# A change to a kernel

A Trainium2 kernel in Tile. Each change is traced through the code before it is run; then its result is given, and at the end why.

## The inputs

From the reference program:

~~~python
D_MODEL = 2048
BATCH = 1
SEQ = 256
DEPTH = 1
CHUNK = 64
D_MIX = D_MODEL
D_MLSTM = D_MIX // 2
MLSTM_HEADS = 4
MLSTM_HEAD_DIM = D_MLSTM // MLSTM_HEADS
D_RGLRU = D_MIX - D_MLSTM
RG_BLOCKS = 8
RG_BLOCK_DIM = D_RGLRU // RG_BLOCKS
CONV_WIDTH = 4
RG_C = 8.0
D_FF = 5632
FFN_WEIGHT = 0.5
ALPHA = float((2 * DEPTH) ** 0.25)
BETA = float((8 * DEPTH) ** -0.25)
LN_EPS = 1e-5
N_SUBLAYERS = 3
IN_COLS = 4 * D_MLSTM + 2 * MLSTM_HEADS + 2 * D_RGLRU
kernel_name = "hybrid_mlstm_rglru_macaron_block"
_drawn_inputs = setup_inputs
def setup_inputs(seed: int = 0) -> dict:
    key = jax.random.key(seed)
    ks = jax.random.split(key, 24)
    nrm = jax.random.normal
    f32 = jnp.float32
    x = nrm(ks[0], (BATCH, SEQ, D_MODEL), f32)
    c = nrm(ks[1], (BATCH, D_MODEL), f32)
    w_ada = nrm(ks[2], (DEPTH, D_MODEL, N_SUBLAYERS * 3 * D_MODEL), f32) * D_MODEL ** -0.5
    b_ada = 0.01 * nrm(ks[3], (DEPTH, N_SUBLAYERS * 3 * D_MODEL), f32)
    ffn1_w13 = nrm(ks[4], (DEPTH, D_MODEL, 2 * D_FF), f32) * D_MODEL ** -0.5
    ffn1_w2 = nrm(ks[5], (DEPTH, D_FF, D_MODEL), f32) * (D_FF ** -0.5 * BETA)
    w_in = nrm(ks[6], (DEPTH, D_MODEL, IN_COLS), f32) * D_MODEL ** -0.5
    f_start = 4 * D_MLSTM + MLSTM_HEADS
    b_in = 0.01 * nrm(ks[7], (DEPTH, IN_COLS), f32)
    b_in = b_in.at[:, f_start:f_start + MLSTM_HEADS].add(
        jnp.linspace(3.0, 6.0, MLSTM_HEADS, dtype=f32))
    mlstm_norm_g = 1.0 + 0.02 * nrm(ks[8], (DEPTH, MLSTM_HEADS, MLSTM_HEAD_DIM), f32)
    rg_conv_w = nrm(ks[9], (DEPTH, CONV_WIDTH, D_RGLRU), f32) * CONV_WIDTH ** -0.5
    rg_conv_b = 0.01 * nrm(ks[10], (DEPTH, D_RGLRU), f32)
    rg_wa = nrm(ks[11], (DEPTH, RG_BLOCKS, RG_BLOCK_DIM, RG_BLOCK_DIM), f32) * RG_BLOCK_DIM ** -0.5
    rg_ba = 0.01 * nrm(ks[12], (DEPTH, D_RGLRU), f32)
    rg_wx = nrm(ks[13], (DEPTH, RG_BLOCKS, RG_BLOCK_DIM, RG_BLOCK_DIM), f32) * RG_BLOCK_DIM ** -0.5
    rg_bx = 0.01 * nrm(ks[14], (DEPTH, D_RGLRU), f32)
    a_pow = jax.random.uniform(ks[15], (DEPTH, D_RGLRU), f32, 0.9, 0.999)
    p = a_pow ** (1.0 / RG_C)
    rg_lambda = jnp.log(p) - jnp.log1p(-p)
    w_out = nrm(ks[16], (DEPTH, D_MIX, D_MODEL), f32) * (D_MIX ** -0.5 * BETA)
    ffn2_w13 = nrm(ks[17], (DEPTH, D_MODEL, 2 * D_FF), f32) * D_MODEL ** -0.5
    ffn2_w2 = nrm(ks[18], (DEPTH, D_FF, D_MODEL), f32) * (D_FF ** -0.5 * BETA)
    ln_g = 1.0 + 0.02 * nrm(ks[19], (DEPTH, N_SUBLAYERS, D_MODEL), f32)
    ln_b = 0.01 * nrm(ks[20], (DEPTH, N_SUBLAYERS, D_MODEL), f32)
    return {"x": x, "c": c, "w_ada": w_ada, "b_ada": b_ada,
            "ffn1_w13": ffn1_w13, "ffn1_w2": ffn1_w2,
            "w_in": w_in, "b_in": b_in, "mlstm_norm_g": mlstm_norm_g,
            "rg_conv_w": rg_conv_w, "rg_conv_b": rg_conv_b,
            "rg_wa": rg_wa, "rg_ba": rg_ba, "rg_wx": rg_wx, "rg_bx": rg_bx,
            "rg_lambda": rg_lambda, "w_out": w_out,
            "ffn2_w13": ffn2_w13, "ffn2_w2": ffn2_w2,
            "ln_g": ln_g, "ln_b": ln_b}
def setup_inputs(seed=0):
    import zlib
    import numpy as np
    out = dict(_drawn_inputs(seed))
    spreads = {}
    factors = {'b_ada': 4.294,
     'mlstm_norm_g': 8.0,
     'rg_conv_b': 8.0,
     'rg_ba': 8.0,
     'rg_bx': 8.0,
     'ln_b': 2.912}
    for name, (base, spread) in spreads.items():
        noise = np.random.default_rng([zlib.crc32(name.encode()), seed]).standard_normal(out[name].shape)
        drawn = base * np.exp(spread * noise) if base else spread * noise
        out[name] = __import__('jax').numpy.asarray(drawn.astype(out[name].dtype))
    for name, factor in factors.items():
        out[name] = (out[name] * factor).astype(out[name].dtype)
    return out
~~~

## The kernel

This version passes the check below. Parts that the changes do not touch are left out, as marked.

~~~python
from contextlib import ExitStack, contextmanager
from itertools import chain
import numpy as np
import concourse.bass as bass
import concourse.tile as tile
from concourse import mybir
from concourse._compat import with_exitstack
from concourse.masks import make_identity
F32 = mybir.dt.float32
F32R = mybir.dt.float32r
AF = mybir.ActivationFunctionType
ALU = mybir.AluOpType
P = 128
D = 2048
S = 256
KT = D // P
NT = S // P
DFF = 5632
NFF = DFF // P
H = 4
DH = 256
CW = 4
RG_C = 8.0
ALPHA = float(2.0 ** 0.25)
EPS = 1e-5
GRP = 8
STAGES = (2, 3, 3, 4, 4)
RAMP = 24
EARLY = (0, 1, 2)
RAMP_RATE = (1.0, 0.67, 0.89, 0.67, 0.6)
FFN1_RATE = 0.6
MIX_RATE = 0.55
FFN2_RATE = 0.3
MOD_ACT = (3, 2)
SLOT = 2176
AFF = 1536
NORM_DVE = 1024
@with_exitstack
def block_kernel(ctx: ExitStack, tc: tile.TileContext, a: dict, out: bass.AP):
    nc = tc.nc
    cst = ctx.enter_context(tc.tile_pool(name="cst", bufs=1))
    big = ctx.enter_context(tc.tile_pool(name="big", bufs=1))
    wp = ctx.enter_context(tc.tile_pool(name="wp", bufs=1))
    psp = ctx.enter_context(tc.tile_pool(name="psp", bufs=8, space=bass.MemoryType.PSUM))
    sm = ctx.enter_context(tc.tile_pool(name="sm", bufs=4))
    ph = ctx.enter_context(tc.tile_pool(name="ph", bufs=1))
    def slot(name, dtype=F32):
        return ph.tile([P, SLOT], dtype, tag="slot", bufs=6, name=name)
    def spare():
        return [slot(w, F32R)[:, 0:2048] for w in ("sh", "sl")]
    def bank(name):
        return psp.tile([P, 512], F32, tag="ps", name=name)
    def raw_tile(name):
        return wp.tile([P, 2048], F32, tag="raw", bufs=4, name=name)
    credit = [0.0, 0.0]
    fine = [False]
    def load(src, name, into=None):
        tick()
        raw = raw_tile("r" + name)
        nc.sync.dma_start(raw, src)
        return raw, name, into
    def split(tile, act, low):
        raw, name, into = tile
        hi, lo = into() if into else [wp.tile([P, 2048], F32R, tag=w, bufs=3, name=w[0] + name) for w in ("hi", "lo")]
        step = 512 if fine[0] else 2048
        cols = [slice(c, c + step) for c in range(0, 2048, step)]
        for w in cols:
            act.copy(cut(hi, w), like(raw[:, w], hi))
        for w in cols:
            low.tensor_sub(cut(lo, w), like(raw[:, w], lo), cut(hi, w).bitcast(F32))
        return hi, lo
    def load_w(src, name, into=None):
        return split(load(src, name, into), nc.scalar, nc.vector)
    def cut(t, w):
        return t[:, w] if len(t.shape) == 2 else t[:, w.start // P:w.stop // P, :]
    def like(ap, t):
        return ap if len(t.shape) == 2 else ap.rearrange("p (a b) -> p a b", b=P)
    class Pinned:
        def __init__(self, engine):
            self.engine = engine
            self.last = None
        def __getattr__(self, op):
            def issue(*args, **kw):
                self.last = getattr(self.engine, op)(*args, **kw)
                tc.keep_in_program_order(self.last)
                return self.last
            return issue
    V, A, G, T = (Pinned(e) for e in (nc.vector, nc.scalar, nc.gpsimd, nc.tensor))
    @contextmanager
    def behind():
        with ExitStack() as stack:
            for e in (V, A, G):
                stack.enter_context(tc.issue_after(e.last.ins))
            yield
    ident = cst.tile([P, P], F32, name="ident")
    make_identity(nc, ident)
    mhalf = cst.tile([P, 1], F32, name="mhalf")
    nc.gpsimd.memset(mhalf, -0.5)
    def rows_of(ps, col):
        for k in range(4):
            nc.tensor.matmul(ps[:, k * P:(k + 1) * P], col[:, k:k + 1].to_broadcast([P, P]), ident,
                             start=True, stop=True)
    scb = big.tile([P, D], F32, name="scb")
    sc = cst.tile([P, KT], F32, name="sc")
    nc.scalar.dma_start(sc, a["c"])
    nc.scalar.activation(sc, sc, AF.Silu)
    for n in range(4):
        ps = bank(f"pc{n}")
        rows_of(ps, sc[:, 4 * n:4 * n + 4])
        nc.scalar.copy(scb[:, n * 512:(n + 1) * 512], ps)
    x = big.tile([P, NT, D], F32, name="x")
    u2 = big.tile([P, KT, 2, S], F32R, name="u2")
    uh, ul = u2[:, :, 0, :], u2[:, :, 1, :]
    badac = cst.tile([P, 3, 3, KT], F32, name="badac")
    adac = cst.tile([P, 3, 3, KT], F32, name="adac")
    modc = adac[:, :, 0:2, :]
    gate = big.tile([P, D], F32, name="gate")
    todo = list(enumerate(_ada_tiles()))
    def ada_tile():
        i, (s, j, kt) = todo.pop(0)
        raw = raw_tile(f"ada{i}")
        nc.sync.dma_start(raw, a["w_ada"][i])
        nc.vector.tensor_tensor_reduce(raw, raw, scb, 1.0, badac[:, s, j, kt:kt + 1], ALU.mult, ALU.add,
                                       adac[:, s, j, kt:kt + 1])
    def ada_until(s, j, kt):
        while any(key == (s, j, kt) for _, key in todo):
            ada_tile()
    def tick():
        credit[0] += credit[1]
        while todo and credit[0] >= 1.0:
            credit[0] -= 1.0
            ada_tile()
    def gate_rows(s, weight):
        for n in range(4):
            ps = bank(f"adag{s}{n}")
            rows_of(ps, adac[:, s, 2, 4 * n:4 * n + 4])
            nc.scalar.mul(gate[:, n * 512:(n + 1) * 512], ps, weight)
    def rstd_of(var, name):
        v = sm.tile([P, 1], F32, tag="ve", name="ve" + name)
        nc.gpsimd.tensor_scalar_add(v, var, EPS)
        r = sm.tile([P, 1], F32, tag="rs", name="rs" + name)
        nc.gpsimd.tensor_tensor(r, v, mhalf, op=ALU.pow)
        return r
    def stats_of(src, name):
        st = sm.tile([P, 4, 6], F32, tag="st", name="st" + name)
        for n in range(4):
            nc.vector.bn_stats(st[:, n, :], src[:, n * 512:(n + 1) * 512])
        return st
    def aggr(st, name):
        mv = sm.tile([P, 2], F32, tag="mv", name="mv" + name)
        nc.vector.bn_aggr(mv, st.rearrange("p a b -> p (a b)"))
        return mv, rstd_of(mv[:, 1:2], name)
    def moments(st, nm):
        mv, r = aggr(st, nm)
        b = sm.tile([P, 1], F32, tag="nb", name="nb" + nm)
        nc.scalar.mul(b, mv[:, 0:1], -1.0)
        nc.scalar.activation(b, b, AF.Copy, scale=r)
        return mv, r, b
    def normed(st, t, n, nm, on_vector=0):
        mv, r, b = moments(st, nm)
        for k in range(0, D, 512):
            c = slice(k, k + 512)
            if k < on_vector:
                nc.vector.tensor_scalar(n[:, c], x[:, t, c], mv[:, 0:1], r, op0=ALU.subtract, op1=ALU.mult)
            else:
                nc.scalar.activation(n[:, c], x[:, t, c], AF.Identity, bias=b, scale=r)
    def modulate(s, ns, k0, k):
        for kt in range(k0, k0 + k, 2):
            w = min(2, k0 + k - kt)
            ps = bank(f"tu{s}_{kt}")
            for j in range(w):
                for t in range(NT):
                    nc.tensor.transpose(ps[:, j * S + t * P:j * S + (t + 1) * P],
                                        ns[t][:, (kt + j) * P:(kt + j + 1) * P], ident)
            u = sm.tile([P, 2, S], F32, tag="u", bufs=2, name=f"u{s}_{kt}")
            for j in range(w):
                nc.scalar.activation(u[:, j, :], ps[:, j * S:(j + 1) * S], AF.Identity,
                                     bias=modc[:, s, 0, kt + j:kt + j + 1],
                                     scale=modc[:, s, 1, kt + j:kt + j + 1])
            nc.scalar.copy(uh[:, kt:kt + w, :], u[:, 0:w, :])
            nc.vector.tensor_sub(ul[:, kt:kt + w, :], u[:, 0:w, :], uh[:, kt:kt + w, :].bitcast(F32))
    def ln_rows(s):
        gb = []
        for w in ("ln_g", "ln_b"):
            r = raw_tile(f"{w}{s}")
            nc.sync.dma_start(r, a[w][s:s + 1, :].to_broadcast([P, D]))
            gb.append(r)
        return gb
    def stat_w(ps, hl, w0=0, k0=0, k=KT, first=True, last=True):
        hi, lo = hl
        for j in range(k):
            w = slice(w0 + j * P, w0 + (j + 1) * P)
            st = first and j == 0
            sp = last and j == k - 1
            nc.tensor.matmul(ps, hi[:, w], uh[:, k0 + j, :], start=st, stop=False)
            nc.tensor.matmul(ps, hi[:, w], ul[:, k0 + j, :], start=False, stop=False)
            nc.tensor.matmul(ps, lo[:, w], uh[:, k0 + j, :], start=False, stop=sp)
    def stat_u(ps, hl):
        hi, lo = hl
        for k in range(KT):
            w = slice(k * P, (k + 1) * P)
            nc.tensor.matmul(ps, hi[:, w], u2[:, k].rearrange("p w b -> p (w b)"), start=k == 0, stop=False)
            nc.tensor.matmul(ps[:, 0:S], lo[:, w], uh[:, k, :], start=False, stop=k == KT - 1)
    def mov_t(ps, hl, acth, actl, k0, t, first, last):
        hi, lo = hl
        tk = slice(t * P, (t + 1) * P)
        for j in range(4):
            w = slice(j * 512, (j + 1) * 512)
            o = like(ps, hi)
            nc.tensor.matmul(o, acth[:, k0 + j, tk], cut(hi, w), start=first and j == 0, stop=False)
            nc.tensor.matmul(o, acth[:, k0 + j, tk], cut(lo, w), start=False, stop=False)
            mm = nc.tensor.matmul(o, actl[:, k0 + j, tk], cut(hi, w), start=False, stop=last and j == 3)
        return mm
    pend = []
    def later(tiles, work):
        pend.append([tiles, work])
    def tile_done(mm):
        for p in pend:
            p[0] -= 1
        while pend and pend[0][0] <= 0:
            with tc.issue_after(mm.ins):
                pend.pop(0)[1]()
    def flush():
        while pend:
            pend.pop(0)[1]()
    def mov_w(pss, hl, acth, actl, k0, first, last):
        for t in range(NT):
            mm = mov_t(pss[t], hl, acth, actl, k0, t, first, last)
        tile_done(mm)
    def half(t):
        return lambda: [u[:, :, t * P:(t + 1) * P] for u in (uh, ul)]
    def rows(k):
        return lambda: [u2[:, i:i + 4].rearrange("p a w b -> p (a w b)") for i in (k, k + 4)]
    def residual(s, t, n, y, sts):
        c = slice(n * 512, (n + 1) * 512)
        g = sm.tile([P, 512], F32, tag="gy", bufs=2, name=f"gy{s}{t}{n}")
        nc.vector.tensor_mul(g, y, gate[:, c])
        (nc.gpsimd if sts else nc.vector).tensor_add(x[:, t, c], x[:, t, c], g)
        if sts:
            nc.vector.bn_stats(sts[t][:, n, :], x[:, t, c])
    def scale_x():
        for t in range(NT):
            A.mul(x[:, t, :], x[:, t, :], ALPHA)
    def rstd_in_order(var, nm, sign=1.0):
        v = sm.tile([P, 1], F32, tag="ve", name="ve" + nm)
        G.tensor_scalar(v, var, sign, EPS, op0=ALU.mult, op1=ALU.add)
        r = sm.tile([P, 1], F32, tag="rs", name="rs" + nm)
        G.tensor_tensor(r, v, mhalf, op=ALU.pow)
        return r
    def boundary(s, ps, hls, order, mm, sts, following):
# ... lines 251 to 256 left out
        if following:
            late = [k for k in range(4) if k not in ready]
            fw.update((k, load(tiles[k], f"{nm}{k}")) for k in late)
            sbt = sm.tile([P, 2], F32, tag="sb", bufs=1, name=f"sb{s}")
            sb, sbs = sbt[:, 0:1], sbt[:, 1:2]
        def products(t):
            for n in order[t]:
                if (t, n) not in ps:
                    ps[t, n] = bank(f"tl{s}{t}{n}")
                mm(ps[t, n], t, n)
        def take(t, n):
            gy = sm.tile([P, 512], F32, tag="gy", bufs=2, name=f"gy{s}{t}{n}")
            V.tensor_mul(gy, ps[t, n], gate[:, cs[n]])
            yield
            V.tensor_add(x[:, t, cs[n]], x[:, t, cs[n]], gy)
            yield
            V.bn_stats(sts[t][:, n, :], x[:, t, cs[n]])
            yield
        def norm(t):
            mv = sm.tile([P, 2], F32, tag="mv", name=f"mvp{s}{t}")
            V.bn_aggr(mv, sts[t].rearrange("p a b -> p (a b)"))
            r = rstd_in_order(mv[:, 1:2], f"p{s}{t}")
            sq = sm.tile([P, 2, 4], F32, tag="sq", bufs=2, name=f"sq{s}{t}")
            for c in cs:
                V.scalar_tensor_tensor(x[:, t, c], x[:, t, c], mv[:, 0:1], g[:, c], op0=ALU.subtract, op1=ALU.mult)
                yield
            for n, c in enumerate(cs):
                if following:
                    V.scalar_tensor_tensor(x[:, t, c], x[:, t, c], r, b[:, c], op0=ALU.mult, op1=ALU.add,
                                           accum_out=sq[:, 0, n:n + 1])
                    junk = sm.tile([P, 512], F32, tag="u", bufs=2, name=f"junk{s}{t}{n}")
                    A.activation(junk, x[:, t, c], AF.Square, bias=sbs, scale=D ** -0.5,
                                 accum_out=sq[:, 1, n:n + 1])
                else:
                    V.scalar_tensor_tensor(x[:, t, c], x[:, t, c], r, b[:, c], op0=ALU.mult, op1=ALU.add)
                    nc.sync.dma_start(out[t * P:(t + 1) * P, c], x[:, t, c])
                yield
            if following:
                tot = sm.tile([P, 4], F32, tag="tot", bufs=2, name=f"tot{s}{t}")
                V.tensor_reduce(tot[:, 0:2], sq, op=ALU.add, axis=mybir.AxisListType.X)
                V.tensor_scalar(tot[:, 2:3], tot[:, 0:1], 1.0 / D, sb, op0=ALU.mult, op1=ALU.add)
                V.scalar_tensor_tensor(tot[:, 3:4], tot[:, 2:3], tot[:, 2:3], tot[:, 1:2], op0=ALU.mult,
                                       op1=ALU.subtract)
                r = rstd_in_order(tot[:, 3:4], f"n{s}{t}", -1.0)
                nm_ = sm.tile([P, 2], F32, tag="nb", name=f"nbn{s}{t}")
                A.activation(nm_[:, 0:1], tot[:, 2:3], AF.Identity, bias=sb, scale=-1.0)
                A.activation(nm_[:, 1:2], nm_[:, 0:1], AF.Copy, scale=r)
                mrb[t] = nm_[:, 0:1], r, nm_[:, 1:2]
                yield
        def n_of(t, n, k):
            m, r, nb = mrb[t]
            if k == 0:
                V.tensor_scalar(n[:, cs[k]], x[:, t, cs[k]], m, r, op0=ALU.add, op1=ALU.mult)
            else:
                A.activation(n[:, cs[k]], x[:, t, cs[k]], AF.Identity, bias=nb, scale=r)
        def turned(t, n, k):
            pt = bank(f"tu{s}{t}_{k}")
            for j in range(4):
                T.transpose(pt[:, j * P:(j + 1) * P], n[:, (4 * k + j) * P:(4 * k + j + 1) * P], ident)
            return pt
        def u_of(t, pt, k, u=None):
            whole = u is not None
            if not whole:
                u = sm.tile([P, 4, P], F32, tag="u", bufs=2, name=f"u{s}{t}_{k}")
            for j in range(4):
                h, m = (modc[:, s + 1, i, 4 * k + j:4 * k + j + 1] for i in range(2))
                A.activation(u[:, j, :], pt[:, j * P:(j + 1) * P], AF.Identity, bias=h, scale=m)
            if not whole:
                split_u(t, u, k)
        def split_u(t, u, k):
            tk = slice(t * P, (t + 1) * P)
            A.copy(uh[:, 4 * k:4 * k + 4, tk], u)
            V.tensor_sub(ul[:, 4 * k:4 * k + 4, tk], u, uh[:, 4 * k:4 * k + 4, tk].bitcast(F32))
        def whole_t(ps, raw, u, last):
            for j in range(4):
                nc.tensor.matmul(ps, u[:, j, :], raw[:, cs[j]], start=False, stop=last and j == 3)
        def takes(t, ns):
            for n in ns:
                yield from take(t, n)
        def run(steps, m=100):
            for _ in range(m):
                if next(steps, steps) is steps:
                    return
        mrb, pss = {}, []
# ... lines 341 to 367 left out
        pt = {}
        pt[0] = turned(0, n0, 0)
        pt[1] = turned(0, n0, 1)
        def first(k):
            if k in late:
                whole_t(ps0, fw[k][0], un[k], k == 3)
            else:
                mov_t(ps0, fw[k], uh, ul, k * 4, 0, k == 0, k == 3)
        for k in range(4):
            run(other, 4)
            u_of(0, pt[k], k, un.get(k))
            if k < 2:
                n_of(0, n0, k + 2)
            if k:
                first(k - 1)
            if k < 2:
                pt[k + 2] = turned(0, n0, k + 2)
        run(other)
        n_of(1, n1, 0)
        n_of(1, n1, 1)
        pt[0] = turned(1, n1, 0)
        first(3)
        pt[1] = turned(1, n1, 1)
        rest = list(late)
        for k in range(4):
            u_of(1, pt[k], k)
            if k < 2:
                n_of(1, n1, k + 2)
# ... lines 396 to 400 left out
            if k < 2:
                pt[k + 2] = turned(1, n1, k + 2)
        for k in late:
            split_u(0, un[k], k)
        mov_t(ps1, fw[3], uh, ul, 12, 1, False, True)
        fine[0] = False
        nxt.append(pss)
    def new_stats(s):
        return [sm.tile([P, 4, 6], F32, tag="sts", bufs=2, name=f"sts{s}{t}") for t in range(NT)]
    def ffn(s, w13, w2, start, following=None):
        yacc = [slot(f"yacc{t}")[:, 0:D] for t in range(NT)]
        groups = [list(range(g, min(g + GRP, NFF))) for g in range(0, NFF, GRP)]
        hts = {}
        evac = []
        b0 = RAMP // 4 if start else 0
        sts = new_stats(s)
        def new_h(gi):
            hts[gi] = [slot(f"{w}{gi}", F32R)[:, 0:GRP * S].rearrange("p (a b) -> p a b", a=GRP) for w in ("hth", "htl")]
        def rows_block(b, pg=None):
            i = 8 * (b - b0)
            if pg is None:
                pg = [bank(f"fg{s}{b}{t}") for t in range(NT)]
                for k in range(4):
                    mov_w(pg, load_w(w13[i + k], f"fg{s}_{b}{k}"), uh, ul, k * 4, k == 0, k == 3)
            pv = [bank(f"fv{s}{b}{t}") for t in range(NT)]
            for k in range(4):
                mov_w(pv, load_w(w13[i + 4 + k], f"fv{s}_{b}{k}"), uh, ul, k * 4, k == 0, k == 3)
            if 4 * b // GRP not in hts:
                new_h(4 * b // GRP)
            gated(b, pg, pv)
        def gated(b, g, v):
            hth, htl = hts[4 * b // GRP]
            i = 4 * b % GRP
            sgs = []
            for t in range(NT):
                sg = sm.tile([P, 512], F32, tag="u", bufs=2, name=f"sg{s}{b}{t}")
                nc.scalar.activation(sg, g[t], AF.Silu)
                nc.vector.tensor_mul(sg, sg, v[t])
                sgs.append(sg)
            def turn():
                for t in range(NT):
                    tk = slice(t * P, (t + 1) * P)
                    ps = bank(f"th{b}{t}")
                    for j in range(4):
                        nc.tensor.transpose(ps[:, j * P:(j + 1) * P], sgs[t][:, j * P:(j + 1) * P], ident)
                    ps = ps.rearrange("p (a b) -> p a b", a=4)
                    nc.scalar.copy(hth[:, i:i + 4, tk], ps)
                    nc.vector.tensor_sub(htl[:, i:i + 4, tk], ps, hth[:, i:i + 4, tk].bitcast(F32))
            later(2, turn)
        units = RAMP // 2
        room = [r[:, 512 * i:512 * (i + 1)] for r in (*yacc, gate) for i in range(4)]
        room += [x[:, i // 4, 512 * (i % 4):512 * (i % 4 + 1)] for i in range(8)]
        part = [None, None] + [room[2 * i:2 * i + 2] for i in range(units - 2)]
        def ramp(ns):
            kept = {}
            n_w = k0 = 0
            ns, rest = ns()
            for st, k in enumerate(STAGES):
                credit[:] = 0.0, RAMP_RATE[st]
                first, last = st == 0, st == len(STAGES) - 1
                if last:
                    new_h(0)
                    new_h(1)
                held = {}
                hls = {}
                def tile_of(i):
                    nonlocal n_w
                    if i not in hls:
                        hls[i] = load_w(a["w13_r"][n_w], f"ra{n_w}")
                        n_w += 1
                    return hls[i]
                def banks(q):
                    if q < 2:
                        if first:
                            kept[q] = [bank(f"kp{q}{t}") for t in range(NT)]
                        return kept[q]
                    return [bank(f"rp{st}_{q}{t}") for t in range(NT)]
                def products(q, pss, j0, nj):
                    a0, a1 = j0 == 0, j0 + nj == k
                    if q in kept:
                        a0, a1 = a0 and first, a1 and last
                    for j in range(j0, j0 + nj):
                        tile_of((q * k + j) // 4)
                    for t in range(NT):
                        tk = slice(t * P, (t + 1) * P)
                        for j in range(j0, j0 + nj):
                            hi, lo = tile_of((q * k + j) // 4)
                            w = slice((q * k + j) % 4 * 512, (q * k + j) % 4 * 512 + 512)
                            nc.tensor.matmul(pss[t], uh[:, k0 + j, tk], hi[:, w], start=a0 and j == j0, stop=False)
                            nc.tensor.matmul(pss[t], uh[:, k0 + j, tk], lo[:, w], start=False, stop=False)
                            mm = nc.tensor.matmul(pss[t], ul[:, k0 + j, tk], hi[:, w], start=False,
                                                  stop=a1 and j == j0 + nj - 1)
                    return mm
                if first:
                    ada_until(0, 1, 0)
                    fine[0] = True
                    tile_of(0)
                    fine[0] = False
# ... lines 499 to 504 left out
                    ada_until(0, 1, 1)
                    modulate(0, ns, 1, 1)
                for q in range(units):
                    if q == units - 2 and not last:
                        k1 = k0 + k
                        ada_until(0, 1, k1 + STAGES[st + 1] - 1)
                        modulate(0, ns, k1, STAGES[st + 1])
                    if q in held:
                        pss = held[q]
                        mm = products(q, pss, 1, k - 1)
                    else:
                        pss = banks(q)
                        mm = products(q, pss, 0, k)
                    tile_done(mm)
                    if q not in kept:
                        for ps, p in zip(pss, part[q]):
                            if first:
                                nc.scalar.copy(p, ps)
                            else:
                                nc.vector.tensor_add(p, p, ps)
                    if last and q % 2 and q < 8:
                        gated(q // 2, *(kept.get(i) or part[i] for i in (q - 1, q)))
                k0 += k
        def g1(gi):
            grp = groups[gi]
            if start and gi == 2:
                new_h(gi)
                gated(4, part[8], part[9])
                later(4, lambda: (gated(5, part[10], part[11]), fetch()))
                return
            for b in range(grp[0] // 4, grp[-1] // 4 + 1):
                if b or start:
                    rows_block(b)
        def fetch():
            if True:
                with tc.issue_after(evac[-1].ins):
                    nc.scalar.dma_start(bq, a["b_s"])
                    nc.scalar.dma_start(rgp, a["rgp"])
                for t in range(NT):
                    nc.scalar.dma_start(x[:, t, :], a["x"][t * P:(t + 1) * P, :])
                scale_x()
        def g2(gi):
            grp = groups[gi]
            hth, htl = hts[gi]
            nk = len(grp) // 4
            for n in range(4):
                c = slice(n * 512, (n + 1) * 512)
                pss = [bank(f"py{gi}_{n}_{t}") for t in range(NT)]
                for k in range(nk):
                    kg = grp[0] // 4 + k
                    mov_w(pss, load_w(w2[kg * 4 + n], f"w2{s}_{kg}_{n}"), hth, htl, k * 4,
                          k == 0, k == nk - 1)
                for t in range(NT):
                    if gi == 0:
                        evac.append(nc.scalar.copy(yacc[t][:, c], pss[t]))
                    else:
                        nc.vector.tensor_add(yacc[t][:, c], yacc[t][:, c], pss[t])
        ps_last = {}
        def g2_kept(gi):
            hth, htl = hts[gi]
            for n in range(4):
                for t in range(NT):
                    ps_last[t, n] = bank(f"tl{s}{t}{n}")
                for k in range(2):
                    hl = load_w(w2[(2 * gi + k) * 4 + n], f"w2{s}_{2 * gi + k}_{n}")
                    mov_w([ps_last[t, n] for t in range(NT)], hl, hth, htl, k * 4, k == 0, False)
        done = 0
        if start is not None:
            ramp(start)
            credit[:] = 0.0, FFN1_RATE
            done = 2
            g2(0)
            flush()
        else:
            pg = nxt.pop()
            credit[:] = -2.0, FFN2_RATE
            rows_block(0, pg)
        for gi in range(done, len(groups)):
            g1(gi)
            if gi == 2 and not start:
                scale_x()
            if gi == len(groups) - 2:
                ada_until(s, 2, KT - 1)
                gate_rows(s, 0.5)
            if gi == len(groups) - 1:
                g2_kept(gi - 1)
            elif gi:
                g2(gi - 1)
                if gi == len(groups) - 2:
                    credit[:] = 0.0, 0.0
                    for t in range(NT):
                        for n in range(4):
                            residual(s, t, n, yacc[t][:, n * 512:(n + 1) * 512], None)
        if following:
            ada_until(s + 1, 1, KT - 1)
        hth, htl = hts[len(groups) - 1]
        credit[:] = 0.0, 0.0
        fine[0] = True
        hls = [load_w(w2[(NFF // 4 - 1) * 4 + n], f"w2{s}l{n}", (spare, half(0), half(1), None)[n]) for n in range(4)]
        boundary(s, ps_last, hls, ((0, 1, 2, 3), (3, 0, 1, 2)),
                 lambda ps, t, n: mov_t(ps, hls[n], hth, htl, 0, t, False, True), sts, following)
    def log1p_exp_neg(dst, src, z, q):
        nc.vector.scalar_tensor_tensor(z, src, -1.0, src, op0=ALU.mult, op1=ALU.max)
        nc.scalar.activation(z, z, AF.Exp, scale=-1.0)
        nc.vector.tensor_scalar_add(q, z, 2.0)
        nc.vector.reciprocal(q, q)
        nc.vector.tensor_mul(z, z, q)
        nc.vector.tensor_mul(q, z, z)
        nc.vector.tensor_scalar_mul(dst, q, 1.0 / 17)
        for k in (15, 13, 11, 9, 7, 5, 3):
            nc.vector.scalar_tensor_tensor(dst, dst, 1.0 / k, q, op0=ALU.add, op1=ALU.mult)
        nc.vector.scalar_tensor_tensor(dst, dst, 1.0, z, op0=ALU.add, op1=ALU.mult)
        nc.vector.tensor_scalar_mul(dst, dst, 2.0)
    bq = cst.tile([P, 33], F32, name="bq")
    rgp = cst.tile([P, 8, 8], F32, name="rgp")
    spt = cst.tile([P, 5, 8], F32, name="spt")
    sp8, nsp8 = spt[:, 0, :], spt[:, 1, :]
    def softplus_lambda():
        lam = rgp[:, 7, :]
        log1p_exp_neg(sp8, lam, spt[:, 2, :], spt[:, 3, :])
        nc.vector.tensor_scalar(spt[:, 4, :], lam, -1.0, 0.0, op0=ALU.mult, op1=ALU.max)
        nc.vector.tensor_add(sp8, sp8, spt[:, 4, :])
        nc.vector.tensor_scalar_mul(sp8, sp8, RG_C)
        nc.vector.tensor_scalar_mul(nsp8, sp8, -1.0)
    def mixer(following):
        s = 1
        def v8(tile):
            return tile[:, 0:8 * S].rearrange("p (a b) -> p a b", a=8)
        def causal():
            nc.gpsimd.memset(msk, 0.0)
            nc.gpsimd.affine_select(out=msk, in_=msk, compare_op=ALU.is_ge, fill=-1e30, base=0,
                                    pattern=[[1, S]], channel_multiplier=-1)
        def proj(i0, n, dst, after=None):
            for i in range(n):
                ps = bank(f"pj{i0 + i}")
                stat_u(ps, load_w(a["w_s"][i0 + i], f"s{i0 + i}"))
                nc.scalar.activation(dst[:, i, -S:], ps[:, 0:S], AF.Identity, bias=bq[:, i0 + i:i0 + i + 1])
                nc.vector.tensor_add(dst[:, i, -S:], dst[:, i, -S:], ps[:, S:])
                if after and i in after:
                    after[i]()
        def brow(src, c, name):
            r = sm.tile([P, 512], F32, tag="gy", bufs=2, name=name)
            nc.scalar.dma_start(r, src[:, c].to_broadcast([P, 512]))
            return r
        for n in range(2):
            c = slice(n * 512, (n + 1) * 512)
            w = [a["w_vo"][8 + n * 4 + k] for k in range(4)]
            if n == 0:
                pss = nxt.pop()
                credit[:] = -2.0, MIX_RATE
                og = slot("og")[:, 0:2048].rearrange("p (t d) -> p t d", t=NT)
            else:
                pss = [bank(f"po{n}{t}") for t in range(NT)]
                for k in range(4):
# ... lines 659 to 669 left out
        ig, fg, lf, z4, q4 = [ggt[0:4, i * S:(i + 1) * S] for i in range(5)]
# ... lines 671 to 677 left out
        gcol = sm.tile([P, 64], F32, tag="gcol", bufs=1, name="gcol")[:, 0:8]
        emc = sm.tile([P, 8], F32, tag="emc", bufs=1, name="emc")
        def gates():
            nc.scalar.activation(ig, pif[0:4, :S], AF.Identity, bias=bq[0:4, 0:1])
            nc.scalar.activation(fg, pif[32:36, :S], AF.Identity, bias=bq[32:36, 0:1])
            log1p_exp_neg(lf, fg, z4, q4)
            nc.vector.scalar_tensor_tensor(lf, fg, 0.0, lf, op0=ALU.min, op1=ALU.subtract)
            nc.vector.tensor_tensor_scan(fc, ones, lf, 0.0, op0=ALU.mult, op1=ALU.add)
            nc.vector.tensor_sub(gs, ig, fc)
            nc.vector.tensor_tensor_scan(mx, ones, gs, 0.0, op0=ALU.mult, op1=ALU.max)
            nc.vector.tensor_scalar_mul(nmx, mx, -1.0)
            nc.vector.tensor_add(mt, fc, mx)
        def gate_cols():
            pcol = bank("pcol")
            for t in range(NT):
                T.transpose(pcol[:, t * 4:t * 4 + 4], gs[:, t * P:(t + 1) * P], ident[0:4, 0:4])
                T.transpose(pcol[:, 8 + t * 4:12 + t * 4], mt[:, t * P:(t + 1) * P], ident[0:4, 0:4])
            nc.vector.tensor_copy(gcol, pcol[:, 0:8])
            nc.scalar.activation(emc, pcol[:, 8:16], AF.Exp, scale=-1.0)
# ... lines 697 to 700 left out
        def conv():
            for n in range(8):
                nc.vector.tensor_scalar(xc[:, n, :], xr[:, n, 0:S], rgp[:, 0, n:n + 1], rgp[:, 4, n:n + 1],
                                        op0=ALU.mult, op1=ALU.add)
                for tap in range(1, CW):
                    nc.vector.scalar_tensor_tensor(xc[:, n, :], xr[:, n, tap:tap + S], rgp[:, tap, n:n + 1],
                                                   xc[:, n, :], op0=ALU.mult, op1=ALU.add)
        def rg_gates():
            wax = raw_tile("wax").rearrange("p (a b) -> p a b", a=16)
            nc.sync.dma_start(wax, a["wax"])
            for n in range(8):
                pr = bank(f"pr{n}")
                nc.tensor.matmul(pr[:, 0:S], wax[:, n, :], xc[:, n, :], start=True, stop=True)
                nc.tensor.matmul(pr[:, S:], wax[:, 8 + n, :], xc[:, n, :], start=True, stop=True)
                nc.scalar.activation(rr[:, n, :], pr[:, 0:S], AF.Sigmoid, bias=rgp[:, 5, n:n + 1])
                nc.scalar.activation(ii[:, n, :], pr[:, S:], AF.Sigmoid, bias=rgp[:, 6, n:n + 1])
        def recurrence():
            for n in range(0, 8, 2):
# ... lines 719 to 723 left out
                sq = sm.tile([P, 2, S], F32, tag="u", bufs=2, name=f"sq{n}")
# ... lines 725 to 731 left out
        def rg_out():
            for n in range(0, 8, 2):
                b = slice(n, n + 2)
                t2 = sm.tile([P, 2, S], F32, tag="u", bufs=2, name=f"t2{n}")
                nc.vector.tensor_mul(t2, gg[:, b, :], gg[:, b, :])
                nc.vector.tensor_scalar(t2, t2, 0.044715, 1.0, op0=ALU.mult, op1=ALU.add)
                nc.vector.tensor_mul(t2, t2, gg[:, b, :])
                nc.scalar.activation(t2, t2, AF.Tanh, scale=float(np.sqrt(2.0 / np.pi)))
                nc.vector.scalar_tensor_tensor(t2, t2, 1.0, gg[:, b, :], op0=ALU.add, op1=ALU.mult)
                nc.vector.scalar_tensor_tensor(t2, t2, 0.5, hr[:, b, :], op0=ALU.mult, op1=ALU.mult)
                nc.scalar.copy(rh[:, b, :], t2)
                nc.vector.tensor_sub(rl[:, b, :], t2, rh[:, b, :].bitcast(F32))
# ... lines 744 to 783 left out
        def head_out(h, dw):
            for t in range(NT):
# ... lines 786 to 790 left out
                rd = sm.tile([P, 1], F32, tag="rd", name="rd" + nm)
# ... lines 792 to 795 left out
                st = sm.tile([P, 6], F32, tag="hst", name="hst" + nm)
                nc.vector.bn_stats(st, pn[:, 0:DH])
                mv = sm.tile([P, 2], F32, tag="hmv", name="hmv" + nm)
                nc.vector.bn_aggr(mv, st)
                ve = sm.tile([P, 1], F32, tag="hve", name="hve" + nm)
                nc.vector.tensor_scalar(ve, mv[:, 1:2], rd, rd, op0=ALU.mult, op1=ALU.mult)
                r = rstd_of(ve, "h" + nm)
                nc.vector.tensor_mul(r, r, rd)
                c = slice(h * DH, (h + 1) * DH)
                nc.vector.tensor_scalar(pn[:, 0:DH], pn[:, 0:DH], mv[:, 0:1], r, op0=ALU.subtract, op1=ALU.mult)
                nc.vector.tensor_mul(og[:, t, c], og[:, t, c], pn[:, 0:DH])
        def head_split(h):
            pt = bank(f"pt{h}")
            for j in range(2):
                for t in range(NT):
                    nc.tensor.transpose(pt[:, j * S + t * P:j * S + (t + 1) * P],
                                        og[:, t, h * DH + j * P:h * DH + (j + 1) * P], ident)
            pt = pt.rearrange("p (a b) -> p a b", a=2)
            dh = uh[:, 2 * h:2 * h + 2, :]
            nc.scalar.copy(dh, pt)
            nc.vector.tensor_sub(ul[:, 2 * h:2 * h + 2, :], pt, dh.bitcast(F32))
        sts = new_stats(s)
        pss = {}
        def out_tile(n, k, first, last):
            if first:
                pss[n] = [bank(f"pw{n}{t}") for t in range(NT)]
            ah, al = (uh, ul) if k < 2 else (rh, rl)
            mov_w(pss[n], load_w(a["w_out"][k * 4 + n], f"wo{n}{k}"), ah, al, k % 2 * 4, first, last)
            if last:
                for t in range(NT):
                    residual(s, t, n, pss[n][t], sts)
        dws = {}
        for h in range(H):
            qt_ = sm.tile([P, 2, S], F32, tag="u", bufs=2, name=f"qt{h}")
# ... lines 830 to 834 left out
            qts = qt_
        out_tile(0, 2, True, False)
        head_out(H - 2, dws[H - 2])
        dws[H - 1] = head(H - 1, qts)
        out_tile(0, 3, False, False)
        head_out(H - 1, dws[H - 1])
        out_tile(1, 2, True, False)
        for h in range(H):
            head_split(h)
        out_tile(1, 3, False, False)
        for n in range(2):
            out_tile(n, 0, False, False)
            out_tile(n, 1, False, True)
        for i, k in enumerate((2, 3, 0, 1)):
            out_tile(2, k, i == 0, i == 3)
        ada_until(2, 1, KT - 1)
        credit[:] = 0.0, 0.0
        fine[0] = True
        order = ((2, 3, 0, 1), (2, 0, 3, 1))
        hls = {k: load_w(a["w_out"][k * 4 + 3], f"wo3{k}", {1: rows(8), 3: spare}.get(k)) for k in order[0]}
        def last(ps, t, n):
            for i, k in enumerate(order[t]):
                ah, al = (uh, ul) if k < 2 else (rh, rl)
                mov_t(ps, hls[k], ah, al, k % 2 * 4, t, i == 0, i == 3)
        boundary(s, {}, hls, ((3,), (3,)), last, sts, following)
    def start():
        for t in range(NT):
            for c in range(0, D, 1024):
                nc.sync.dma_start(x[:, t, c:c + 1024], a["x"][t * P:(t + 1) * P, c:c + 1024])
        nc.scalar.dma_start(badac.rearrange("p a b c -> p (a b c)"), a["b_ada"])
        nc.vector.tensor_scalar_add(badac[:, :, 1, :], badac[:, :, 1, :], 1.0)
        n0 = [slot(f"n0{t}")[:, 0:D] for t in range(NT)]
        mom = [moments(stats_of(x[:, t, :], f"x{t}"), f"x{t}") for t in range(NT)]
        def norm(c):
            for t in range(NT):
                mv, r, b = mom[t]
                nc.scalar.activation(n0[t][:, c], x[:, t, c], AF.Identity, bias=b, scale=r)
        norm(slice(0, STAGES[0] * P))
        return n0, lambda: norm(slice(STAGES[0] * P, D))
    nxt = []
    ffn(0, a["w13_1"], a["w2_1"], start, (a["w_vo"][8:12], "o0", (0, 2, 1), (2,)))
    softplus_lambda()
    mixer((a["w13_2"][0:4], "fg", (0, 1), (1,)))
    ffn(2, a["w13_2"], a["w2_2"], None)
def _ada_tiles():
    out = [(0, j, kt) for kt in range(KT) for j in range(2)] + [(0, 2, kt) for kt in range(KT)]
    out += [(1, j, kt) for kt in range(KT) for j in range(2)] + [(1, 2, kt) for kt in range(KT)]
    out += [(2, j, kt) for kt in range(KT) for j in range(2)] + [(2, 2, kt) for kt in range(KT)]
    return out
def _cols(w):
    k, n = w.shape
    return np.ascontiguousarray(w.reshape(k // P, P, n // P, P).transpose(2, 1, 0, 3)).reshape(n // P, P, k)
def _rows(w):
    k, n = w.shape
    return np.ascontiguousarray(w.reshape(k // 512, 4, P, n // 512, 512).transpose(0, 3, 2, 1, 4)).reshape(
        k // 512, n // 512, P, 2048)
def _chan(v):
    return np.ascontiguousarray(v.reshape(-1, P).T)
def _layout(x, c, w_ada, b_ada, ffn1_w13, ffn1_w2, w_in, b_in, mlstm_norm_g, rg_conv_w, rg_conv_b, rg_wa, rg_ba,
            rg_wx, rg_bx, rg_lambda, w_out, ffn2_w13, ffn2_w2, ln_g, ln_b):
    o = {}
    o["x"] = np.ascontiguousarray(x[0])
    o["c"] = _chan(c[0])
    w = w_ada[0].reshape(D, 3, 3, KT, P).transpose(1, 2, 3, 4, 0)
    o["w_ada"] = np.stack([w[t] for t in _ada_tiles()])
    o["b_ada"] = _chan(b_ada[0])
    for i, (w13, w2) in enumerate(((ffn1_w13, ffn1_w2), (ffn2_w13, ffn2_w2)), 1):
        o[f"w13_{i}"] = np.concatenate([
            _rows(np.ascontiguousarray(w13[0][:, c + v:c + v + 512])).reshape(-1, P, 2048)
            for c in range(RAMP * P if i == 1 else 0, DFF, 512) for v in (0, DFF)])
        o[f"w2_{i}"] = _rows(w2[0]).reshape(-1, P, 2048)
    w = ffn1_w13[0].reshape(KT, P, 2, DFF // 512, 512)[:, :, :, :RAMP // 4]
    k0, tiles = 0, []
    for k in STAGES:
        t = w[k0:k0 + k].transpose(3, 2, 0, 1, 4).reshape(RAMP * k // 8, 4, P, 512)
        tiles.append(t.transpose(0, 2, 1, 3).reshape(-1, P, 2048))
        k0 += k
    o["w13_r"] = np.concatenate(tiles)
# ... lines 913 to 915 left out
    for j in range(2):
        wif[:, 32 * j:32 * j + 4] = w[:, 4096 + 4 * j:4100 + 4 * j]
        bif[32 * j:32 * j + 4] = b[4096 + 4 * j:4100 + 4 * j]
    order = [slice(4104, 5128), slice(5128, 6152), slice(1024, 2048), slice(0, 1024)]
    o["w_s"] = np.concatenate([_cols(wif)] + [_cols(np.ascontiguousarray(w[:, r])) for r in order])
    o["b_s"] = _chan(np.concatenate([bif] + [b[r] for r in order]))
    o["w_vo"] = np.concatenate([
        _rows(np.ascontiguousarray(w[:, r])).transpose(1, 0, 2, 3).reshape(8, P, 2048)
        for r in (slice(2048, 3072), slice(3072, 4096))])
    o["b_vo"] = np.ascontiguousarray(b[2048:4096].reshape(1, 2048))
    o["mng"] = np.ascontiguousarray(mlstm_norm_g[0].reshape(1, 1024))
    o["rgp"] = np.ascontiguousarray(np.stack(
        [_chan(rg_conv_w[0, t]) for t in range(CW)] +
        [_chan(r[0]) for r in (rg_conv_b, rg_ba, rg_bx, rg_lambda)], 1))
# ... lines 930 to 934 left out
def kernel(**inputs):
    import concourse.bacc as _bacc
    from concourse.bass_utils import run_bass_kernel_spmd as _run
    arrays = {f"in_{k}": v for k, v in _layout(**{k: np.asarray(v) for k, v in inputs.items()}).items()}
    nc = _bacc.Bacc("TRN2", target_bir_lowering=False, num_devices=1)
    aps = {k[3:]: nc.dram_tensor(k, v.shape, mybir.dt.from_np(v.dtype), kind="ExternalInput").ap()
           for k, v in arrays.items()}
    o = nc.dram_tensor("out_dram", (S, D), F32, kind="ExternalOutput").ap()
    with tile.TileContext(nc, schedule_with_timeline_sim=True) as tc:
        block_kernel(tc, aps, o)
    r = _run(nc, [arrays], core_ids=[0])
    return np.asarray(r.results[0]["out_dram"]).reshape(1, S, D)
~~~

## The check

Each version is built for the chip and then run in the instruction-level simulator with its race detector on. The run must end, and the outputs must be finite and agree with the reference within bounds. A version can fail by a data race, a semaphore race, a deadlock, NaN or inf, wrong values, a read of memory that it has not written, or a refusal by the build. The simulator fills memory that was never written with NaN and refuses most reads of bytes that still belong to an earlier tile. Tile gives a tile its slot at its first write; tiles of one tag take their slots in the order in which the code first writes them, while other ready work may be reordered; a deadlock over slots is found when the kernel is built.

## Change 1, to the kernel above

~~~diff
--- before.py
+++ after.py
@@ -24,10 +24,10 @@
 ALPHA = float(2.0 ** 0.25)
 EPS = 1e-5
 GRP = 8
-STAGES = (2, 3, 3, 4, 4)
-RAMP = 24
+STAGES = (2, 4, 5, 5)
+RAMP = 32
 EARLY = (0, 1, 2)
-RAMP_RATE = (1.0, 0.67, 0.89, 0.67, 0.6)
+RAMP_RATE = (1.0, 0.63, 0.6, 0.6)
 FFN1_RATE = 0.6
 MIX_RATE = 0.55
 FFN2_RATE = 0.3
@@ -44,6 +44,7 @@
     psp = ctx.enter_context(tc.tile_pool(name="psp", bufs=8, space=bass.MemoryType.PSUM))
     sm = ctx.enter_context(tc.tile_pool(name="sm", bufs=4))
     ph = ctx.enter_context(tc.tile_pool(name="ph", bufs=1))
+    dram = ctx.enter_context(tc.tile_pool(name="dram", bufs=1, space=bass.MemoryType.DRAM))
     def slot(name, dtype=F32):
         return ph.tile([P, SLOT], dtype, tag="slot", bufs=6, name=name)
     def spare():
@@ -98,8 +99,7 @@
     nc.gpsimd.memset(mhalf, -0.5)
     def rows_of(ps, col):
         for k in range(4):
-            nc.tensor.matmul(ps[:, k * P:(k + 1) * P], col[:, k:k + 1].to_broadcast([P, P]), ident,
-                             start=True, stop=True)
+            nc.tensor.transpose(ps[:, k * P:(k + 1) * P], col[:, k:k + 1].to_broadcast([P, P]), ident)
     scb = big.tile([P, D], F32, name="scb")
     sc = cst.tile([P, KT], F32, name="sc")
     nc.scalar.dma_start(sc, a["c"])
@@ -131,10 +131,13 @@
             credit[0] -= 1.0
             ada_tile()
     def gate_rows(s, weight):
-        for n in range(4):
-            ps = bank(f"adag{s}{n}")
-            rows_of(ps, adac[:, s, 2, 4 * n:4 * n + 4])
-            nc.scalar.mul(gate[:, n * 512:(n + 1) * 512], ps, weight)
+        pt = bank(f"adag{s}")
+        nc.tensor.transpose(pt[0:KT, 0:P], adac[:, s, 2, :], ident)
+        row = sm.tile([KT, P], F32, tag="grow", bufs=1, name=f"grow{s}")
+        nc.scalar.mul(row, pt[0:KT, 0:P], weight)
+        line = dram.tile([1, D], F32, name=f"line{s}")
+        nc.gpsimd.dma_start(line.rearrange("o (k p) -> (o k) p", p=P), row)
+        nc.gpsimd.dma_start(gate, line.to_broadcast([P, D]))
     def rstd_of(var, name):
         v = sm.tile([P, 1], F32, tag="ve", name="ve" + name)
         nc.gpsimd.tensor_scalar_add(v, var, EPS)
@@ -428,39 +431,46 @@
             if 4 * b // GRP not in hts:
                 new_h(4 * b // GRP)
             gated(b, pg, pv)
-        def gated(b, g, v):
+        def gated(b, g, v, fresh=None):
+            sg = []
+            for t in range(NT):
+                w = sm.tile([P, 512], F32, tag="u", bufs=2, name=f"sg{s}{b}{t}")
+                nc.scalar.activation(w, g[t], AF.Silu)
+                nc.vector.tensor_mul(w, w, v[t])
+                sg.append(w)
+            later(2, lambda: turn(b, sg, fresh))
+        def turn(b, sg, fresh=None):
+            if fresh is not None:
+                new_h(fresh)
             hth, htl = hts[4 * b // GRP]
             i = 4 * b % GRP
-            sgs = []
             for t in range(NT):
-                sg = sm.tile([P, 512], F32, tag="u", bufs=2, name=f"sg{s}{b}{t}")
-                nc.scalar.activation(sg, g[t], AF.Silu)
-                nc.vector.tensor_mul(sg, sg, v[t])
-                sgs.append(sg)
-            def turn():
-                for t in range(NT):
-                    tk = slice(t * P, (t + 1) * P)
-                    ps = bank(f"th{b}{t}")
-                    for j in range(4):
-                        nc.tensor.transpose(ps[:, j * P:(j + 1) * P], sgs[t][:, j * P:(j + 1) * P], ident)
-                    ps = ps.rearrange("p (a b) -> p a b", a=4)
-                    nc.scalar.copy(hth[:, i:i + 4, tk], ps)
-                    nc.vector.tensor_sub(htl[:, i:i + 4, tk], ps, hth[:, i:i + 4, tk].bitcast(F32))
-            later(2, turn)
+                tk = slice(t * P, (t + 1) * P)
+                ps = bank(f"th{b}{t}")
+                for j in range(4):
+                    nc.tensor.transpose(ps[:, j * P:(j + 1) * P], sg[t][:, j * P:(j + 1) * P], ident)
+                ps = ps.rearrange("p (a b) -> p a b", a=4)
+                nc.scalar.copy(hth[:, i:i + 4, tk], ps)
+                nc.vector.tensor_sub(htl[:, i:i + 4, tk], ps, hth[:, i:i + 4, tk].bitcast(F32))
         units = RAMP // 2
-        room = [r[:, 512 * i:512 * (i + 1)] for r in (*yacc, gate) for i in range(4)]
-        room += [x[:, i // 4, 512 * (i % 4):512 * (i % 4 + 1)] for i in range(8)]
-        part = [None, None] + [room[2 * i:2 * i + 2] for i in range(units - 2)]
+        blocks = RAMP // 4
+        room, sgs = {}, {}
+        def rooms():
+            extra = [slot(f"extra{i}")[:, 0:D] for i in range(2)]
+            homes = [None, extra[0], extra[1], yacc[0], gate, yacc[1], x[:, 0, :], x[:, 1, :]]
+            for b in range(1, blocks):
+                q4 = [homes[b][:, 512 * i:512 * (i + 1)] for i in range(4)]
+                room[2 * b], room[2 * b + 1] = q4[0:2], q4[2:4]
         def ramp(ns):
             kept = {}
             n_w = k0 = 0
             ns, rest = ns()
+            rooms()
             for st, k in enumerate(STAGES):
                 credit[:] = 0.0, RAMP_RATE[st]
                 first, last = st == 0, st == len(STAGES) - 1
                 if last:
                     new_h(0)
-                    new_h(1)
                 held = {}
                 hls = {}
                 def tile_of(i):
@@ -517,32 +527,44 @@
                         mm = products(q, pss, 0, k)
                     tile_done(mm)
                     if q not in kept:
-                        for ps, p in zip(pss, part[q]):
+                        for ps, p in zip(pss, room[q]):
                             if first:
                                 nc.scalar.copy(p, ps)
                             else:
                                 nc.vector.tensor_add(p, p, ps)
-                    if last and q % 2 and q < 8:
-                        gated(q // 2, *(kept.get(i) or part[i] for i in (q - 1, q)))
+                    if last and q % 2:
+                        b = q // 2
+                        g, v = (kept.get(i) or room[i] for i in (q - 1, q))
+                        if b == 2:
+                            gated(b, g, v, fresh=1)
+                        elif b < 4:
+                            gated(b, g, v)
+                        else:
+                            sgs[b] = room[9] if b == 5 else g
+                            for t in range(NT):
+                                nc.scalar.activation(sgs[b][t], g[t], AF.Silu)
+                                nc.vector.tensor_mul(sgs[b][t], sgs[b][t], v[t])
                 k0 += k
         def g1(gi):
             grp = groups[gi]
-            if start and gi == 2:
+            if start and gi in (2, 3):
                 new_h(gi)
-                gated(4, part[8], part[9])
-                later(4, lambda: (gated(5, part[10], part[11]), fetch()))
+                b = 2 * gi
+                later(1, lambda: turn(b, sgs[b]))
+                later(3, lambda: turn(b + 1, sgs[b + 1]))
+                if gi == 3:
+                    later(3, fetch)
                 return
             for b in range(grp[0] // 4, grp[-1] // 4 + 1):
                 if b or start:
                     rows_block(b)
         def fetch():
-            if True:
-                with tc.issue_after(evac[-1].ins):
-                    nc.scalar.dma_start(bq, a["b_s"])
-                    nc.scalar.dma_start(rgp, a["rgp"])
-                for t in range(NT):
-                    nc.scalar.dma_start(x[:, t, :], a["x"][t * P:(t + 1) * P, :])
-                scale_x()
+            with tc.issue_after(evac[-1].ins):
+                nc.scalar.dma_start(bq, a["b_s"])
+                nc.scalar.dma_start(rgp, a["rgp"])
+            for t in range(NT):
+                nc.scalar.dma_start(x[:, t, :], a["x"][t * P:(t + 1) * P, :])
+            scale_x()
         def g2(gi):
             grp = groups[gi]
             hth, htl = hts[gi]
@@ -591,7 +613,6 @@
             elif gi:
                 g2(gi - 1)
                 if gi == len(groups) - 2:
-                    credit[:] = 0.0, 0.0
                     for t in range(NT):
                         for n in range(4):
                             residual(s, t, n, yacc[t][:, n * 512:(n + 1) * 512], None)
@@ -858,11 +879,12 @@
                 mov_t(ps, hls[k], ah, al, k % 2 * 4, t, i == 0, i == 3)
         boundary(s, {}, hls, ((3,), (3,)), last, sts, following)
     def start():
+        nc.scalar.dma_start(badac.rearrange("p a b c -> p (a b c)"), a["b_ada"])
+        nc.vector.tensor_scalar_add(badac[:, :, 1, :], badac[:, :, 1, :], 1.0)
+        ada_tile()
         for t in range(NT):
             for c in range(0, D, 1024):
                 nc.sync.dma_start(x[:, t, c:c + 1024], a["x"][t * P:(t + 1) * P, c:c + 1024])
-        nc.scalar.dma_start(badac.rearrange("p a b c -> p (a b c)"), a["b_ada"])
-        nc.vector.tensor_scalar_add(badac[:, :, 1, :], badac[:, :, 1, :], 1.0)
         n0 = [slot(f"n0{t}")[:, 0:D] for t in range(NT)]
         mom = [moments(stats_of(x[:, t, :], f"x{t}"), f"x{t}") for t in range(NT)]
         def norm(c):
~~~

### Trace

1. The diff, in its order.
- Constants: `STAGES` has four entries summing to 16, `RAMP` is 32, `RAMP_RATE` has four entries.
- New DRAM pool `dram`.
- `rows_of`: fp32 matmul by `ident` becomes a transpose.
- `gate_rows`: one transpose into a bank, a 16x128 `grow` tile (512 bytes per partition), then two gpsimd DMAs through `line`.
- `gated` and `turn` are separated; `turn` may call `new_h(fresh)`.
- `rooms()` replaces `room` and `part`, with two `extra` tiles of tag `slot`.
- The end of `ramp`: blocks 4 to 7 are gated in place into `sgs`.
- `g1` handles groups 2 and 3 from `sgs`; `fetch` moves to group 3.
- The credit reset before the residuals goes.
- `start`: the `badac` load, the add and one `ada_tile()` come first.

2. Do weights and indices still match? Stage tiles in `_layout` number `RAMP * k // 8` = 4k: 8, 16, 20, 20. The kernel has units = 16, so 16k pieces of 512 columns at four per tile, again 4k. The transpose `(3, 2, 0, 1, 4)` orders block, g/v, k; unit q is block q//2, with g for even q. With k = 5, q = 0 needs tiles 0 and 1, q = 3 (pieces 15 to 19) tiles 3 and 4, q = 15 (75 to 79) tiles 18 and 19. Two at most are live against `bufs=3`. The ordinary `w13_1` begins at column 4096, leaving blocks 8 to 10; `b0` = 8, so `i` starts at 0. `modulate` with k = 5 runs widths 2, 2, 1. All agree.

3. Can the six `slot` buffers deadlock? First writes run `n00`, `n01`, then in stage 0 `extra0` (q=2), `extra1` (q=4), `yacc0` (q=6), `yacc1` (q=10): six, full. Next is `hth0`/`htl0` in `turn(0)`, at q=3 of the last stage. The `n0` tiles are last read by the `modulate` at q=14 of stage 2, earlier on every queue, so two buffers are free. `hth1`/`htl1` come in `turn(2)`, through `fresh=1`. `gated(2)` at q=5 pends with 2, so `turn(2)` runs at the `tile_done` of q=7. By then `extra0` was last read by `gated(1)` at q=3 and `extra1` by `gated(2)` at q=5. Group 2 takes the buffers of h0 after `g2(0)`, group 3 those of h1 after `g2(1)`, group 4 those of h2 after `g2(2)`. No cycle appears.

4. Does the `u` tag (2 buffers) jam? `gated(0)` at q=1 is turned at q=3's `tile_done`, before `gated(1)` writes. The same holds for 1 to 2 and 2 to 3; `turn(3)` runs at q=9. No `modulate` runs in the last stage. Blocks 4 to 7 use no `u`. Closed by `tile_done(mm)` standing before the `gated` call.

5. Are the in-place blocks overwritten? Block 4 lives in `gate`: g in columns 0 to 1023, v in 1024 to 2047. `sgs[4]` is g. Block 5 is in `yacc1`, and `sgs[5]` is `room[9]`, block 4's v, dead after block 4's multiply at q=9; block 5 writes it at q=11. So `yacc1` is free for the first evacuation in `g2(0)`. `yacc0` (block 3) was read at q=7. Blocks 6 and 7 stay in `x`. `turn(4)` and `turn(5)` run at tiles 1 and 3 of `g2(1)`, `turn(6)` and `turn(7)` at tiles 1 and 3 of `g2(2)`, then `fetch` reloads `x`. `pend` is popped from the front, so `fetch` follows `turn(7)`. `gate` is rewritten only at group 4. Each overwrite follows its reads in the code, and Tile orders them.

6. Is `x` read for `n0` after being used as room? `rest` must be called for `ns` columns from 256 on; no printed line calls it, so the call lies among lines 499 to 504, ahead of the q loop. Room in `x` is first written at q=12.

7. Is `room[0]` ever looked up? `kept.get(i) or room[i]` stops at the list for q = 0, 1, and `if q not in kept` guards the sum. The left operand for q ≥ 2 is None, and `room` has keys 2 to 15. Closed.

8. Is the new `gate_rows` right? `adac[:, s, 2, :]` is [128, 16]; its transpose is [16, 128], in `pt[0:16, 0:128]`. ScalarE evacuates it with the weight. The rearranged `line` is [16, 128] with row k at element 128k, so element 128k+p is channel kt=k, lane p, the old order. The broadcast read repeats only a source, which the Trainium skill's DMA page allows. That page also warns that two DMAs through one engine are not ordered; the dependency is on the tile `line`, so the second waits on the first's semaphore. Neither DMA touches PSUM or casts.

9. Does `rows_of` as a transpose give the same? Its input is the column broadcast to [128, 128]; the output at (m, n) is col[n], as before. Both sides are fp32. Four transposes in one bank do not accumulate, and the Trainium skill's PSUM page says that packing is fine.

10. Does the moved start read early? The `badac` load and the +1 precede `ada_tile()`, whose `scb` is filled above; it pops (0, 0, 0) and `ada_until` skips absent keys. The removed credit reset only lets `ada_tile` go on in the last FFN1 group; credit is zeroed before `hls`.

11. Does 512 bytes fit? Large pools: slot 52224, raw 32768, hi/lo 49152, big 65536, together 199680. Printed `cst` tiles padded to 32 bytes give about 2336; printed `sm` tiles about 10240. That is 212256, and 212768 with `grow`, against roughly 208 KiB = 212992. Very few bytes remain, and some `sm` tiles may be in lines left out, so the total cannot be closed.

12. PSUM: four kept banks, two per unit and transposes stay within eight, as kept banks free at `gated(0)`.

13. Weighing: no ordering, slot or value fault follows from the printed lines. The riskiest new access is the reuse of `extra0`/`extra1` by h1, closed by `fresh=1` running two units after `gated(2)`. What remains open is the tight SBUF sum, a possible refusal. The forecast is a pass.

Verdict before the run: it passes the check (chance of passing: 77 in 100).

### Result

The version passed the check.

## Why change 1 passed

A near version read memory that it had not written, or went out of bounds:

~~~text
RuntimeError: Attempt to read data for sbuf tensor badac_112 (id: 12) accessed memory that's uninitialized
~~~

From that version to this one:

~~~diff
--- before.py
+++ after.py
@@ -880,10 +880,10 @@
         boundary(s, {}, hls, ((3,), (3,)), last, sts, following)
     def start():
+        nc.scalar.dma_start(badac.rearrange("p a b c -> p (a b c)"), a["b_ada"])
+        nc.vector.tensor_scalar_add(badac[:, :, 1, :], badac[:, :, 1, :], 1.0)
         ada_tile()
         for t in range(NT):
             for c in range(0, D, 1024):
                 nc.sync.dma_start(x[:, t, c:c + 1024], a["x"][t * P:(t + 1) * P, c:c + 1024])
-        nc.scalar.dma_start(badac.rearrange("p a b c -> p (a b c)"), a["b_ada"])
-        nc.vector.tensor_scalar_add(badac[:, :, 1, :], badac[:, :, 1, :], 1.0)
         n0 = [slot(f"n0{t}")[:, 0:D] for t in range(NT)]
         mom = [moments(stats_of(x[:, t, :], f"x{t}"), f"x{t}") for t in range(NT)]
~~~

The easiest place to break was the early `ada_tile()` in `start`. It issues `nc.vector.tensor_tensor_reduce(raw, raw, scb, 1.0, badac[:, s, j, kt:kt + 1], ...)`, so the first tile, key (0, 0, 0), reads `badac[:, 0, 0, 0:1]` as the reduction's initial value.

In the passing version `nc.scalar.dma_start(badac.rearrange("p a b c -> p (a b c)"), a["b_ada"])` stands before that call. Tile therefore records the read as coming after the write and makes the reduction wait for the load.

In the near version the load stood after `ada_tile()` and the `x` loads. Tile derives dependencies from the order in which the code traces accesses, so nothing made the reduction wait for a later write. The message names `badac_112` as uninitialized, which fits that read; it does not print the reading instruction, but that read is the only one of `badac` that the near version traces before the load, and the two versions differ only in those two lines' place.

The rule comes from the message and the check's text: most reads of an SBUF tile, this reduction's read of `badac` among them, must follow a write of those bytes in the code. The other operands were ready: `scb` is filled by the `pc` banks earlier, and `raw` is loaded inside `ada_tile`.

On a chip. No chip run of this version is shown, and a pass in the simulator leaves that open.

The trace in hindsight. Step 10 decided it: "The `badac` load and the +1 precede `ada_tile()`", with `scb` filled above. It named the very order that the near version breaks, though step 13 ranked the `extra0`/`extra1` reuse as riskiest.

Step 12 is true but brief: `kept` has q = 0 and 1 with two banks each, and `gated(0)`, which runs at q=1 of the last stage, reads all four and frees them; in earlier stages they stay live, leaving four for pairs `rp` and transposes, which still fits. Step 1's "gated in place" does not hold for block 5, which is gated into `room[9]`, as step 5 says.

Step 6 rested on left-out lines for `rest`; step 11 on unseen `sm` tiles. The pass settles the space doubt for this build and shows no read of unwritten `n0`.

To carry over. When a change moves a call earlier, list every operand of the instructions it issues, accumulator seeds included, and check that a line above the new place writes those bytes.
